# A change to a kernel

A Trainium2 kernel in raw Bass. Each change is traced through the code before it is run; then its result is given, and at the end why.

## The inputs

From the reference program:

~~~python
D_MODEL = 1024
BATCH = 1
SEQ = 512
DEPTH = 2
N_MIXERS = 2
N_GLA_LAYERS = (DEPTH + 1) // 2
N_SWA_LAYERS = DEPTH // 2
GLA_HEADS = 4
GLA_DK = D_MODEL // 2
GLA_DV = D_MODEL
GLA_HK = GLA_DK // GLA_HEADS
GLA_HV = GLA_DV // GLA_HEADS
GLA_GATE_RANK = 16
GLA_GATE_NORMALIZER = 16.0
GLA_CHUNK = 64
GLA_IN = 2 * GLA_DK + 2 * GLA_DV + GLA_GATE_RANK
SWA_HEAD_DIM = 64
SWA_Q_HEADS = D_MODEL // SWA_HEAD_DIM
SWA_GROUP = 8
SWA_KV_HEADS = SWA_Q_HEADS // SWA_GROUP
SWA_WINDOW = 128
SWA_BLOCK = SWA_WINDOW
SWA_IN = (SWA_Q_HEADS + 2 * SWA_KV_HEADS) * SWA_HEAD_DIM
D_FF = 4 * D_MODEL
NORM_EPS = 1e-6
POOL_WINDOWS = (2, 4, 8, 16)
POOL_GROUP = D_MODEL // 8
POOL_WIDTH = POOL_GROUP * len(POOL_WINDOWS)
SSM_D_INNER = D_MODEL
SSM_HEAD_DIM = 64
SSM_HEADS = SSM_D_INNER // SSM_HEAD_DIM
SSM_GROUPS = 2
SSM_STATE = 128
SSM_CONV = 4
SSM_CHUNK = 128
SSM_CONV_DIM = SSM_D_INNER + 2 * SSM_GROUPS * SSM_STATE
EVEN_IN = POOL_WIDTH + SSM_D_INNER + SSM_CONV_DIM + SSM_HEADS
def setup_inputs(seed=0):
    out = dict(first_inputs(seed))
    for name, value in second_inputs(seed + 1).items():
        if name != "x":
            out[name + "_2"] = value
    return out
def setup_inputs(seed=0):
    import zlib
    import numpy as np
    out = dict(_drawn_inputs(seed))
    spreads = {}
    factors = {'gla_b_gate_up': 8.0,
     'swa_sinks': 7.274,
     'pool_scale_2': 3.714,
     'conv_b_2': 8.0,
     'd_skip_2': 8.0,
     'ssm_norm_w_2': 4.522,
     'q_norm_w_2': 8.0,
     'kv_norm_w_2': 5.023,
     'fgate_b_2': 29.944}
    for name, (base, spread) in spreads.items():
        noise = np.random.default_rng([zlib.crc32(name.encode()), seed]).standard_normal(out[name].shape)
        drawn = base * np.exp(spread * noise) if base else spread * noise
        out[name] = __import__('jax').numpy.asarray(drawn.astype(out[name].dtype))
    for name, factor in factors.items():
        out[name] = (out[name] * factor).astype(out[name].dtype)
    return out
~~~

## The kernel

This version passes the check below. Parts that the changes do not touch are left out, as marked.

~~~python
import itertools
from contextlib import ExitStack
from dataclasses import dataclass
import numpy as np
import concourse.bass as bass
from concourse import mybir
F32 = mybir.dt.float32
F32R = mybir.dt.float32r
U32 = mybir.dt.uint32
BF16 = mybir.dt.bfloat16
ALU = mybir.AluOpType
ACT = mybir.ActivationFunctionType
AX = mybir.AxisListType.X
P = 128
T = 512
NT = 4
D = 1024
NEG = -1.0e30
ALPHA = 4.0 ** 0.25
NS = 6
HEAD = 6
TAIL = 6
RW = 512
# ... lines 24 to 33 stand in the diff
    k = np.zeros((P, NCONST), np.float32)
    k[:, C_ID:C_ID + P] = s == c
    k[:, C_TRIB:C_TRIB + P] = (s <= c) & (s // 64 == c // 64)
    k[:, C_TRI:C_TRI + P] = s <= c
    k[:, C_ONE:C_ONE + P] = 1.0
    k[:, C_NEGM:C_NEGM + P] = np.where(s <= c, 0.0, NEG)
    j = np.arange(2 * P)[None, :]
    k[:, C_SWA:C_SWA + 2 * P] = np.where((j > s) & (j <= s + P), 0.0, NEG)
    k[:, C_PW:C_PW + 16] = -0.5
# ... lines 43 to 61 left out
        self.sem, self.n, self.at = sem, 0, {}
    def tick(self, *key, by=1):
        self.n += by
        if key:
            self.at[key] = self.n
        return by
# ... lines 68 to 72 left out
    def wait_ge(self, sig, *key):
        value = sig.n if not key else sig.at[key] if self.counted else sig.at.get(key, 0)
        if self.passed.get(sig, 0) < value:
            self.passed[sig] = value
            self.e.wait_ge(sig.sem, value)
# ... lines 78 to 83 left out
def program(nc, d, out):
    with ExitStack() as ctx:
# ... lines 86 to 98 left out
        AH = sb("AH", [P, 8, T], F32R)
        al_off = base[0]
        AL = sb("AL", [P, 8, T], F32R)
        WH = sb("WH", [P, NS, RW], F32R)
        WL = sb("WL", [P, NS, RW], F32R)
        WS = sb("WS", [P, NS, RW])
        CK = sb("CK", [P, NCONST])
        VC = sb("VC", [P, NV])
        ROWS = sb("ROWS", [P, NR_])
        ST = sb("ST", [P, 256])
        JUNK = sb("JUNK", [P, D])
        SM = sb("SM", [P, 3, 4, 8])
# ... lines 111 to 122 left out
        PS = [ctx.enter_context(nc.psum_tensor(f"PS{i}", [P, 512], F32)) for i in range(8)]
# ... lines 124 to 132 left out
        IDENT = CK[:, C_ID:C_ID + P]
# ... lines 134 to 158 left out
        sKH = take("KH", [P, 2, T], F32R)
        sKL = take("KL", [P, 2, T], F32R)
        sV = take("V", [P, NT, P])
        sS = take("S", [P, 6, 512])
        sPT = take("PT", [P, 4, 512])
# ... lines 164 to 200 left out
        mm = Sig(ctx.enter_context(nc.semaphore("matmul_done")))
        sc = Sig(ctx.enter_context(nc.semaphore("scalar_done")))
        ve = Sig(ctx.enter_context(nc.semaphore("vector_done")))
# ... lines 204 to 212 left out
        BA, BB = [0, 1, 2, 3], [4, 5, 6, 7]
        AHL = [(AH[:, k, :], AL[:, k, :]) for k in range(8)]
# ... lines 215 to 217 left out
        def cols(w, c0, n):
            return lambda kc: [(0, n, w[kc * P:(kc + 1) * P, c0:c0 + n])]
        def row(ap, n):
            return ap.rearrange("(o n) -> o n", o=1).broadcast_to((P, n))
        def vcol(c):
            return VC[:, c:c + 1]
# ... lines 224 to 238 left out
        def weight_in(e, w, i):
# ... lines 240 to 244 left out
            for c, n, ap, *inner in stream[i]:
# ... lines 246 to 248 left out
                elif len(ap.shape) == 3:
                    dst = dst.rearrange("p (a b) -> p a b", a=ap.shape[1])
                e.dma_start(dst, ap).then_inc(landed[s].sem, landed[s].tick(i, by=16))
        def weight_hi(e, w, i):
# ... lines 253 to 258 left out
            e.activation(WH[:, s, 0:n], WS[:, s, 0:n], ACT.Copy).then_inc(hi.sem, hi.tick(i))
        def weight_lo(e, w, i):
# ... lines 261 to 263 left out
            w.wait_ge(hi, i)
            if i in beside:
                e.tensor_tensor(blocks(WH[:, s, 0:384])[:, :, 32:48], blocks(WS[:, s, 0:384])[:, :, 32:48],
                                blocks(WH[:, s, 0:384].bitcast(F32))[:, :, 32:48], ALU.subtract).then_inc(lo.sem, lo.tick(i))
                return
            e.tensor_tensor(WL[:, s, 0:n], WS[:, s, 0:n], WH[:, s, 0:n].bitcast(F32),
                            ALU.subtract).then_inc(lo.sem, lo.tick(i))
        def weight_steps(put, e, w, name, nk, k0=0):
# ... lines 272 to 278 stand in the diff
            i0 = first[name]
            def one(kc, m, weight, x, cs=slice(0, T), start=False, stop=False):
                s, n, b = (i0 + kc) % NS, width(i0 + kc), banks[m]
# ... lines 282 to 293 stand in the diff
                one(kc, m, WL, xh)
                return one(kc, m, WH, xl, stop=kc == nk - 1)
            def count(kc):
                n = width(i0 + kc)
                return (n + mw - 1) // mw if kind == "F" else NT
            k0 = 0
            if head is not None:
                k0 = HEAD
                for half in range(2):
                    if half:
                        head()
                    cs = slice(256 * half, 256 * half + 256) if kind == "F" else slice(0, T)
                    ms = range(count(0)) if kind == "F" else (2 * half, 2 * half + 1)
                    for kcs in (range(HEAD - 2), range(HEAD - 2, HEAD)):
                        for kc in kcs:
                            w.wait_ge(hi, i0 + kc)
                            for at in ready(kc, half, False):
                                w.wait_ge(*at)
                            for m in ms:
                                if kc == 0 and held.get(banks[m]):
                                    w.wait_ge(*held[banks[m]])
                                one(kc, m, WH, xs[kc][0], cs, start=kc == 0 and (kind == "T" or half == 0))
                        for kc in kcs:
                            for at in ready(kc, half):
                                w.wait_ge(*at)
                            for m in ms:
                                one(kc, m, WH, xs[kc][1], cs)
                for kc in range(HEAD):
                    w.wait_ge(lo, i0 + kc)
                    for m in range(count(kc)):
                        q = one(kc, m, WL, xs[kc][0])
                    q.then_inc(mm.sem, mm.tick("used", i0 + kc))
                yield HEAD - 1
            k1 = nk - tail
            for kc in range(k0, k1):
                w.wait_ge(lo, i0 + kc)
                for half in range(2):
                    for at in ready(kc, half):
                        w.wait_ge(*at)
                n = count(kc)
                turns = [(kc, m) for m in range(n)]
                if late and kc < 2:
                    turns = ([(0, 0), (0, 1)], [(1, 0), (1, 1), (0, 2), (0, 3), (1, 2), (1, 3)])[kc]
                for k, m in turns:
                    if k == 0 and held.get(banks[m]):
                        w.wait_ge(*held[banks[m]])
                    q = three(k, m)
                    if k == nk - 1:
                        q.then_inc(mm.sem, mm.tick("done", name, m))
                    elif m == n - 1:
                        q.then_inc(mm.sem, mm.tick("used", i0 + k))
# ... lines 345 to 351 stand in the diff
                        for at in ready(kc, half):
                            w.wait_ge(*at)
                    if kc == 0 and held.get(banks[m]):
                        w.wait_ge(*held[banks[m]])
# ... lines 356 to 362 stand in the diff
        def narrow(e, w, name, src, b, xs, ready, held):
            if name not in first:
                first[name] = i = len(stream)
                rows = src[:, :].rearrange("(k p) c -> p k c", p=P)
                stream.append([(0, 384, rows[:, :, 3072:3088], 0), (0, 384, rows[:, :, 3056:3088], 16),
                               (384, 80, src[0:P, 0:80])])
                beside.add(i)
            i = first[name]
            w.wait_ge(lo, i)
            w.wait_ge(*held[b])
            for kc in range(8):
                for half in range(2):
                    for at in ready(kc, half):
                        w.wait_ge(*at)
                for x in xs[kc]:
                    q = e.matmul(PS[b][:, :], WH[:, i % NS, 48 * kc:48 * kc + P], x, start=kc == 0 and x is xs[0][0],
                                 stop=kc == 7 and x is xs[7][1])
            q.then_inc(mm.sem, mm.tick("done", name, 0))
            mm.name("used", i)
        def run(steps):
            for _ in steps:
                pass
        def pe_feat(e, w, name, src, toks, half, banks, held):
            for j in range(4):
                b = banks[j]
                if held.get(b):
                    w.wait_ge(*held[b])
                for c in range(2):
                    for t in range(2):
                        w.wait_ge(*toks(2 * half + t))
                        q = e.transpose(PS[b][:, (2 * c + t) * P:(2 * c + t + 1) * P], src(2 * half + t, 2 * j + c), IDENT)
                q.then_inc(mm.sem, mm.tick("feat", name, half, j))
                held[b] = (ve, "feat", name, half, 2 * j + 1)
        def act_feat(e, w, name, half, banks, gain, free, js=range(4)):
            hs = slice(256 * half, 256 * half + 256)
            for j in js:
# ... lines 399 to 405 left out
                else:
                    w.wait_ge(ve, "vecs")
                    for c in range(2):
                        e.activation(AH[:, 2 * j + c, hs], p[:, 256 * c:256 * c + 256], ACT.Copy,
                                     scale=vcol(gain + 2 * j + c)).then_inc(sc.sem, sc.tick("feat", name, half, j))
        def dve_feat(e, w, name, half, banks, gain, free, js=range(4)):
            hs = slice(256 * half, 256 * half + 256)
            for j in js:
# ... lines 414 to 417 left out
                if gain is None:
                    e.tensor_tensor(AL[:, 2 * j:2 * j + 2, hs], p[:, :].rearrange("p (c n) -> p c n", c=2),
                                    AH[:, 2 * j:2 * j + 2, hs].bitcast(F32), ALU.subtract).then_inc(
                                        ve.sem, ve.tick("feat", name, half, 2 * j))
                    ve.name("feat", name, half, 2 * j + 1)
                else:
                    for c in range(2):
                        k = 2 * j + c
                        e.scalar_tensor_tensor(AL[:, k, hs], p[:, 256 * c:256 * c + 256], vcol(gain + k),
                                               AH[:, k, hs].bitcast(F32), ALU.mult, ALU.subtract).then_inc(
                                                   ve.sem, ve.tick("feat", name, half, k))
        def feats(name):
            return lambda kc, half, rest=True: [(ve, "feat", name, half, kc) if rest else (sc, "feat", name, half, kc // 2)]
# ... lines 431 to 444 left out
        def pe_rms_close(e, w, name, wsrc, nk, xs, ready, held, evict="sum", head=None):
# ... lines 446 to 498 left out
        def act_rms_close(e, w, name, nk, other, gain, normed, free, head=None):
# ... lines 500 to 513 left out
            late = weight_steps(weight_hi, e, w, name + ".1", nk, nk - TAIL)
# ... lines 515 to 525 left out
        def dve_rms_close(e, w, name, other, w_row, wtok, gain, normed, free, head=None):
# ... lines 527 to 583 left out
        def dve_ln_put(e, w, name, t, cg, b, scale):
            o = X[:, t, cg * 512:(cg + 1) * 512]
            w.wait_ge(mm, "done", f"{name}.{cg}", t)
            if scale == 1.0:
                w.wait_ge(ve, "part", name, t, cg)
# ... lines 589 to 628 left out
        def act_ln_close(e, w, name, nk, b1, free, last=False):
            yield from weight_steps(weight_hi, e, w, name + ".0", nk)
            run(weight_steps(weight_hi, e, w, name + ".1", nk - TAIL))
            late = weight_steps(weight_hi, e, w, name + ".1", nk, nk - TAIL)
# ... lines 633 to 653 left out
        def pe_mlp(e, w, name, layer, ready, held, mid):
            up, down = d["mlp_w_up"][layer], d["mlp_w_down"][layer]
            for half in range(2):
                for g in range(4):
                    b = BA if g % 2 else BB
                    part = f"{name}.up{half}{g}"
                    run(gemm(e, w, part, "F", cols(up, half * 2048 + g * 512, 512), 8, AHL, b, ready, held,
                             head=mid if half + g == 0 else None))
# ... lines 662 to 672 left out
        def act_mlp(e, w, name, gain, normed, head):
            for half in range(2):
                for g in range(4):
                    b = BA if g % 2 else BB
                    part = f"{name}.up{half}{g}"
# ... lines 678 to 680 left out
                    for m in range(4):
                        n = half * 16 + g * 4 + m
                        k, j = n % 2, g * 4 + m
                        w.wait_ge(mm, "done", part, m)
# ... lines 685 to 694 left out
                for cg in range(2):
                    b = BA if cg else BB
                    run(weight_steps(weight_hi, e, w, f"{name}.dn{cg}", 16))
                    for t in range(NT):
                        w.wait_ge(mm, "done", f"{name}.dn{cg}", t)
                        e.activation(Y[:, t, cg * 512:(cg + 1) * 512], PS[b[t]][:, :], ACT.Copy).then_inc(
                            sc.sem, sc.tick("part", name, t, cg))
        def mlp_part(name):
            return lambda t, cg: (Y[:, t, cg * 512:(cg + 1) * 512], (sc, "part", name, t, cg))
        def dve_mlp(e, w, name, w_row, wtok, gain, normed, head):
            for half in range(2):
                for g in range(4):
                    if half + g == 0:
                        head()
                    for m in range(4):
# ... lines 710 to 715 left out
                        e.tensor_tensor(HL[:, j, :], HT[:, k, :], HH[:, j, :].bitcast(F32), ALU.subtract).then_inc(
# ... lines 717 to 730 left out
        def pe_ffn(e, w, name, layer, o, ready, held, mid):
            wg, wu, wd = d["ffn_w_gate_2"][layer], d["ffn_w_up_2"][layer], d["ffn_w_down_2"][layer]
            sets = itertools.cycle(ffn_banks(o))
            for part, (g0, g1) in enumerate(FFN):
                for g in range(g0, g1):
                    b = next(sets)
                    def src(kc, g=g):
# ... lines 738 to 744 left out
                src = lambda cg: cols(wd[g0 * 256:g1 * 256, :], cg * 512, 512)
# ... lines 746 to 812 left out
                            ve.sem, ve.tick("part", name, t, cg))
# ... lines 814 to 845 left out
        def pe_gla(e, w, held):
# ... lines 847 to 859 left out
                            mm.sem, mm.tick("vecs"))
# ... lines 861 to 937 left out
            def outputs(t):
                k = t % 2
                for h in range(4):
# ... lines 941 to 944 left out
                    q = e.matmul(PS[b][:, oc], gAT[:, k, h, :], Y[:, t, h * 256:(h + 1) * 256], start=True, stop=t == 0,
                                 skip_group_check=True)
                    if t:
                        w.wait_ge(ve, "state", t - 1, 3)
                        q = e.matmul(PS[b][:, oc], gQX[:, h, t, 0:P], gS[:, h, :], start=False, stop=True,
                                     skip_group_check=True)
# ... lines 951 to 977 left out
        def act_gla(e, w):
# ... lines 979 to 1075 left out
            act_rms_close(e, w, "gla.out", 8, None, V_MLPPRE, True, [(mm, "done", "gla.out.1", 3)],
                          head=lambda: act_feat(e, w, "gla.o", 1, gD, None, []))
        def dve_gla(e, w):
# ... lines 1079 to 1090 left out
            w.wait_ge(mm, "vecs")
            e.tensor_copy(VC[:, :], PS[BB[0]][:, 0:NV]).then_inc(ve.sem, ve.tick("vecs"))
# ... lines 1093 to 1100 left out
            w.wait_ge(ld["rows"], 0)
            e.tensor_scalar(NSINK[:, :], ROWS[:, R_SINK:R_SINK + 16], -1.0, None, ALU.mult).then_inc(
# ... lines 1103 to 1108 left out
            e.tensor_tensor(gWG[64:80, :], gE[2][64:80, :], gWG[64:80, :].bitcast(F32), ALU.subtract).then_inc(
# ... lines 1110 to 1114 left out
            e.tensor_tensor(gRK[32:48, :], PS[gB[0]][0:16, :], gRK[0:16, :].bitcast(F32), ALU.subtract).then_inc(
                ve.sem, ve.tick("rank"))
            for t in range(NT):
                w.wait_ge(mm, "gate", t)
                e.tensor_tensor(gLA[:, t, :], PS[gA[t]][:, :], ROWS[:, R_BG:R_BG + 512], ALU.add).then_inc(
                    ve.sem, ve.tick("gate", t))
            for t in range(NT):
                w.wait_ge(sc, "ln", t)
                e.scalar_tensor_tensor(gLA[:, t, :], gLA[:, t, :], 0.0, gLN[:, t, :], ALU.min, ALU.subtract).then_inc(
                    ve.sem, ve.tick("loga", t))
            for h in range(4):
# ... lines 1126 to 1130 left out
                e.tensor_tensor(gE[j[2]].rearrange("p (n c) -> p n c", c=64),
                                gBL[:, 0, h, :].rearrange("p (n o) -> p n o", o=1).broadcast_to((P, 8, 64)), b3,
                                ALU.subtract).then_inc(ve.sem, ve.tick("tocome", h))
# ... lines 1134 to 1146 left out
                e.tensor_tensor(ka, gKX[:, h, :, 64:128], dec[:, :, 1:2].broadcast_to((P, NT, 64)), ALU.mult).then_inc(
# ... lines 1148 to 1177 left out
            def normed(t):
                w.wait_ge(po, "grstd", t)
                for h in range(4):
                    e.scalar_tensor_tensor(Y[:, t, h * 256:(h + 1) * 256],
                                           PS[gOUT[h]][:, (h % 2) * 256:(h % 2) * 256 + 256], ST[:, 84 + h:85 + h],
                                           ROWS[:, R_GN:R_GN + 256], ALU.mult, ALU.mult).then_inc(
# ... lines 1184 to 1289 left out
        def pe_attention(e, w, A, held, steps):
            n, name = A.n, A.name
            for u in steps:
# ... lines 1293 to 1328 left out
                if 0 <= v < n:
# ... lines 1330 to 1339 left out
                    for i in range(0, H, per):
                        for kb in range(nk):
                            for par in range(2):
                                o = PS[b][64 * par:64 * par + 64, (c + i) * P:(c + i + per) * P]
                                q = e.matmul(o.rearrange("p (h n) -> p h n", h=per), G.v(2 * (c + i) + par, kb),
                                             p4[par][:, i:i + per, kb, :], start=kb == 0, stop=kb == nk - 1,
                                             skip_group_check=True)
# ... lines 1347 to 1351 left out
        def act_attention(e, w, A, steps):
            n, name = A.n, A.name
            for u in steps:
                G = A.ends(u - 4)
                if G is not None:
                    w.wait_ge(mm, "pv", name, u - 4)
                    for at in A.free:
                        w.wait_ge(*at)
                    e.activation(AH[:, G.c:G.c + 4, G.t * P:(G.t + 1) * P],
                                 PS[A.ob + G.i % 2][:, :].rearrange("p (c n) -> p c n", c=4), ACT.Copy).then_inc(
                                     sc.sem, sc.tick("put", name, G.i))
                v = u - 2
                if 0 <= v < n:
                    for par in range(2):
                        if A.copier(v, par) is not sc:
                            continue
                        o = A.turned(v, par)
                        w.wait_ge(mm, "turned", name, v, par)
                        if v >= 2:
                            w.wait_ge(mm, "pv", name, v - 2)
                        e.activation(o, PS[A.tb + par][:, 0:o.shape[1]], ACT.Copy).then_inc(
                            sc.sem, sc.tick("turned", name, v, par))
                if u < n:
                    G, c, H = A.pairs[u]
                    W, gs, b = G.W, G.i % 3, A.sb + 2 * (u % 2)
                    for par in range(2):
                        S = A.scores(u, par)
                        w.wait_ge(ve, "negmax", name, u, par)
                        if u >= 3:
                            w.wait_ge(mm, "turned", name, u - 3, par)
                        for i in range(H):
                            h = 2 * (c + i) + par
                            e.activation(S[:, i * W:(i + 1) * W], PS[b + par][:, i * W:(i + 1) * W], ACT.Exp,
                                         bias=SM[:, gs, 1, h:h + 1], scale=G.scale,
                                         accum_out=SM[:, gs, 2, h:h + 1]).then_inc(sc.sem, sc.tick("exp", name, u, par))
                    if G.sink is not None:
                        w.wait_ge(ve, "sink", name, u)
                        e.activation(A.stats(u, 3), A.stats(u, 3), ACT.Exp).then_inc(sc.sem, sc.tick("sink", name, u))
        def dve_attention(e, w, A, steps):
            n, name = A.n, A.name
            for u in steps:
                if u < n:
                    G, c, H = A.pairs[u]
                    b = A.sb + 2 * (u % 2)
                    for par in range(2):
                        src = PS[b + par][:, 0:H * G.W].rearrange("p (h w) -> p h w", h=H)
                        w.wait_ge(mm, "score", name, u, par)
                        if G.sink is not None:
                            e.tensor_reduce(A.stat(u, 0, par), src, AX, ALU.max).then_inc(ve.sem, ve.tick("max", name, u))
                        else:
                            e.tensor_reduce(A.stat(u, 1, par), src, AX, ALU.max, negate=True).then_inc(
# ... lines 1403 to 1421 left out
                if 0 <= x < n:
                    sums = A.stats(x, 2)
                    if A.pairs[x][0].sink is not None:
# ... lines 1425 to 1431 left out
                    for par in range(2):
                        if A.divider(par) is ve:
                            divide(e, A, x, par, ve)
                G = A.ends(u - 4)
                if G is not None:
                    c, ts = slice(G.c, G.c + 4), slice(G.t * P, (G.t + 1) * P)
                    w.wait_ge(sc, "put", name, G.i)
                    e.tensor_tensor(AL[:, c, ts], PS[A.ob + G.i % 2][:, :].rearrange("p (c n) -> p c n", c=4),
                                    AH[:, c, ts].bitcast(F32), ALU.subtract).then_inc(ve.sem, ve.tick("put", name, G.i))
        def divide(e, A, x, par, done):
            G, c, H = A.pairs[x]
            p3 = A.scores(x, par).rearrange("p (h w) -> p h w", h=H)
            r = A.stat(x, 2, par).rearrange("p (h o) -> p h o", o=1).broadcast_to((P, H, G.W))
            e.tensor_tensor(p3, p3, r, ALU.mult).then_inc(done.sem, done.tick("prob", A.name, x, par))
        def pool_attention(e, w, A, pairs):
            for x in pairs:
                w.wait_ge(ve, "prob", A.name, x, 0)
                divide(e, A, x, 1, po)
        sw = d["swa_w_in"][0]
        def swa_group(t, kv):
# ... lines 1452 to 1464 stand in the diff
            run(gemm(e, w, "swa.q0", "F", cols(sw, 0, 512), 8, AHL, BB, feats("mlp0"), held,
# ... lines 1466 to 1488 stand in the diff
            return GB[:, 2, cg * 512:(cg + 1) * 512], (ld["gains1"], 0)
        def act_swa(e, w):
            act_feat(e, w, "mlp0", 1, BA, V_MIXPRE + 8, [])
            w.wait_ge(ve, "vecs")
            def q_out(g, ms=range(4)):
                for m in ms:
                    c = 4 * g + m
                    w.wait_ge(mm, "done", f"swa.q{g}", m)
                    for z in range(2):
                        r = slice(64 * z, 64 * z + 64)
                        e.activation(sQ[r, 2 * c + z, :], PS[(BB, BA)[g][m]][r, :], ACT.Identity,
# ... lines 1500 to 1521 stand in the diff
            load(e, "gains1", (GB[:, 0, :], row(d["ln_mix_post"][1], D)), (GB[:, 1, :], row(d["ln_mlp_post"][1], D)),
                 (GB[:, 2, :], row(d["swa_b_out"][0], D)))
            act_rms_close(e, w, "swa.out", 8, swa_bias, V_MLPPRE + 8, True, [(mm, "done", "swa.out.1", 3)])
        def dve_swa(e, w):
            dve_feat(e, w, "mlp0", 1, BA, V_MIXPRE + 8, [])
            def q_rest(g, ms=range(4)):
                for c in [4 * g + m for m in ms]:
                    w.wait_ge(sc, "swa.q", c)
                    for z in range(2):
                        r, o = slice(64 * z, 64 * z + 64), slice(64 - 64 * z, 128 - 64 * z)
                        e.scalar_tensor_tensor(sQ[o, 2 * c + z, :], PS[(BB, BA)[g][c % 4]][r, :],
# ... lines 1533 to 1561 stand in the diff
                    next(late, None)
            pool_rms_close(e, w, "swa.out", 8, True)
        def act_log1p(e, w, name, z, t1, u, ln):
            w.wait_ge(ve, name, "z")
            e.activation(t1, z, ACT.Abs).then_inc(sc.sem, sc.tick(name, "abs"))
            w.wait_ge(sc, name, "abs")
            e.activation(t1, t1, ACT.Exp, scale=-1.0).then_inc(sc.sem, sc.tick(name, "exp"))
            w.wait_ge(ve, name, "rest")
            e.activation(ln, u, ACT.Ln).then_inc(sc.sem, sc.tick(name, "ln"))
        def dve_log1p(e, w, name, t1, u, dd, ln):
# ... lines 1572 to 1576 left out
            e.tensor_tensor(dd, t1, dd, ALU.subtract).then_inc(ve.sem, ve.tick(name, "rest"))
# ... lines 1578 to 1585 left out
        eA, eB = BB, BA
        eX0 = eA[1:] + eA[:1]
        DTF = [eDT[:, j, :] for j in range(10)]
        DT = [a.rearrange("p (t e) -> p t e", t=NT) for a in DTF]
        U = TB[:, :, :].rearrange("p a (b n) -> p (a b) n", b=2)
        ACC = [eACC0, eACC1]
        EXS = [(ePH[:, k, :], ePL[:, k, :]) for k in range(4)] + AHL
# ... lines 1593 to 1612 left out
        def pe_even(e, w, held):
            run(gemm(e, w, "ev.u", "T", cols(ew, 0, 512), 8, AHL, eA, feats("mlp1"), held,
                     head=lambda: pe_feat(e, w, "mlp1", x_tile, lambda t: (ve, "x", "mlp1", t), 1, BA, held)))
# ... lines 1616 to 1676 left out
            for kc in gemm(e, w, "ev.x0", "F", cols(ew, 1536, 512), 8, AHL, eX0, feats("mlp1"), held,
                           late=True):
# ... lines 1679 to 1687 left out
            def xs_tokens(c):
# ... lines 1689 to 1693 left out
                q.then_inc(mm.sem, mm.tick("xs", c))
# ... lines 1695 to 1707 left out
            def decay_rows():
# ... lines 1709 to 1713 left out
                q.then_inc(mm.sem, mm.tick("rows"))
# ... lines 1715 to 1739 left out
            def seg(u):
                b = eA[2 + u % 2]
                w.wait_ge(*held[b])
                w.wait_ge(ve, "rows")
# ... lines 1744 to 1746 left out
                e.matmul(PS[b][:, :], PAIR[:, u:u + 1].broadcast_to((96, P)), eAR[:, :], start=True, stop=False,
                         skip_group_check=True)
                e.matmul(PS[b][:, :], MB[:, 2 * P:3 * P], MB[:, 3 * P:7 * P], start=False, stop=True,
                         skip_group_check=True).then_inc(mm.sem, mm.tick("seg", u))
# ... lines 1751 to 1764 left out
            for u in range(2, 18):
# ... lines 1766 to 1775 left out
                w.wait_ge(ve, "xs", 3 + 4 * (v // 8))
# ... lines 1777 to 1793 left out
        def act_even(e, w):
# ... lines 1795 to 1799 left out
            def pool_mix(g):
                w.wait_ge(mm, "mix", g)
                e.activation(ePH[:, g, :], PS[eA[g]][:, :], ACT.Copy, scale=vcol(V_PSC + g)).then_inc(
# ... lines 1803 to 1807 left out
            def taps(c):
# ... lines 1809 to 1811 left out
                elif c < 8:
                    w.wait_ge(mm, "xs", c - 4)
                e.activation(eCV[:, c % 4, :], PS[conv_bank(c)][:, :], ACT.Identity, bias=vcol(V_CB + c),
                             scale=vcol(V_CW + 36 + c)).then_inc(sc.sem, sc.tick("tap", c))
# ... lines 1816 to 1824 left out
            for kc in weight_steps(weight_hi, e, w, "ev.x0", 8):
# ... lines 1826 to 1833 left out
                elif kc == 3:
                    act_log1p(e, w, "softplus", DTF[0], DTF[1], DTF[2], DTF[4])
                    e.activation(ST[:, 140:156], ROWS[:, R_ALOG:R_ALOG + 16], ACT.Exp).then_inc(sc.sem, sc.tick("a"))
# ... lines 1837 to 1849 left out
            def z_cols(cg, banks):
                for t in range(NT):
                    w.wait_ge(mm, "done", f"ev.z{cg}", t)
                    w.wait_ge(ve, "x", "mlp1", t)
                    e.activation(Y[:, t, cg * 512:(cg + 1) * 512], PS[banks[t]][:, :], ACT.Silu).then_inc(
                        sc.sem, sc.tick("z", t, cg))
            z_cols(0, eA)
            def decay(u):
# ... lines 1858 to 1865 left out
                for t in range(NT):
                    e.activation(l_buf(u)[:, t, :], PS[eA[2 + u % 2]][:, t * P:(t + 1) * P], ACT.Exp,
                                 bias=DT[6][:, t, u:u + 1]).then_inc(sc.sem, sc.tick("l", u))
            for kc in weight_steps(weight_hi, e, w, "ev.z1", 6):
                if kc == 1:
                    w.wait_ge(mm, "rows")
                    w.wait_ge(sc, "rows0")
                    e.activation(eAR[0:16, :], PS[eA[3]][0:16, :], ACT.Copy).then_inc(sc.sem, sc.tick("rows"))
# ... lines 1874 to 1901 left out
        def dve_even(e, w):
# ... lines 1903 to 1913 left out
            def pool_mix(g):
                w.wait_ge(sc, "mix", g)
                e.scalar_tensor_tensor(ePL[:, g, :], PS[eA[g]][:, :], vcol(V_PSC + g), ePH[:, g, :].bitcast(F32), ALU.mult,
                                       ALU.subtract).then_inc(ve.sem, ve.tick("mix", g))
# ... lines 1918 to 1965 left out
                e.tensor_tensor(pair(eXS[:, :, cs]), p4, dt, ALU.mult).then_inc(ve.sem, ve.tick("xs", c))
# ... lines 1967 to 1975 left out
                ve.sem, ve.tick("rows"))
# ... lines 1977 to 2093 left out
        F = [oF[:, j, :].rearrange("p (t e) -> p t e", t=NT) for j in range(4)]
# ... lines 2095 to 2098 left out
        def causal_group(fox, t):
# ... lines 2100 to 2103 left out
            def gate(e, w, o, h):
                w.wait_ge(ve, "frow")
                e.matmul(o, PAIR[:, h:h + 1].broadcast_to((96, P)), oFR[:, 0:W], start=False, stop=False,
                         skip_group_check=True)
# ... lines 2108 to 2120 left out
        def pe_odd(e, w, held):
# ... lines 2122 to 2124 left out
            run(gemm(e, w, "odd.l", "T", lsrc, 8, AHL, oB1, feats("ffn0"), held,
                     head=lambda: pe_feat(e, w, "ffn0", x_tile, lambda t: (ve, "x", "ffn0", t), 1, BB, held)))
# ... lines 2127 to 2191 left out
            def kv(z):
# ... lines 2193 to 2218 left out
        def act_odd(e, w):
# ... lines 2220 to 2247 left out
            for kc in weight_steps(weight_hi, e, w, "odd.v", 8):
                if kc in LAT:
                    c, b = LAT[kc]
                    w.wait_ge(mm, "lat", c)
                    e.activation(AH[:, c, :], PS[b][:, :], ACT.Copy, scale=vcol(V_QN + c if c < 4 else V_KN + c - 4)).then_inc(
# ... lines 2253 to 2281 left out
        def dve_odd(e, w):
# ... lines 2283 to 2291 left out
            e.scalar_tensor_tensor(oF[:, 0, :], oF[:, 0, :], 0.0, oF[:, 1, :], ALU.min, ALU.subtract).then_inc(
# ... lines 2293 to 2300 left out
            e.scalar_tensor_tensor(oFR[32:40, :], PS[oB1[1]][0:8, :], -1.0, oFR[0:8, :].bitcast(F32), ALU.mult,
                                   ALU.subtract).then_inc(ve.sem, ve.tick("frow"))
# ... lines 2303 to 2321 left out
            for c, b in LAT.values():
                w.wait_ge(sc, "latf", c)
                e.scalar_tensor_tensor(AL[:, c, :], PS[b][:, :], vcol(V_QN + c if c < 4 else V_KN + c - 4),
                                       AH[:, c, :].bitcast(F32), ALU.mult, ALU.subtract).then_inc(ve.sem, ve.tick("latf", c))
# ... lines 2326 to 2380 left out
            pe_feat(e, w, "mlp0", y_tile, hn("mlp0"), 0, BA, held)
# ... lines 2382 to 2447 left out
        for engine in (tensor, scalar, vector, gpsimd, sync):
# ... lines 2449 to 2467 left out
_INS = ["x", "ln_mix_pre", "ln_mix_post", "ln_mlp_pre", "ln_mlp_post", "gla_w_in", "gla_w_gate_up", "gla_b_gate_up",
        "gla_g_norm", "gla_w_out", "swa_w_in", "swa_b_in", "swa_sinks", "swa_w_out", "swa_b_out", "mlp_w_up",
        "mlp_w_down", "even_w_in_2", "pool_w_2", "pool_scale_2", "conv_w_2", "conv_b_2", "dt_bias_2", "a_log_2",
# ... lines 2471 to 2473 left out
def kernel(**inputs):
    import numpy as _np
    import concourse.bacc as _bacc
    from concourse import mybir as _mybir
    from concourse.bass_utils import run_bass_kernel_spmd as _run
    nc = _bacc.Bacc("TRN2", target_bir_lowering=False, num_devices=1)
    arrays, d = {}, {}
    k_const, k_band, k_rope = shape_constants()
# ... lines 2482 to 2492 stand in the diff
    for name, a in given:
        arrays[f"in_{name}_dram"] = a
        d[name] = nc.dram_tensor(f"in_{name}_dram", a.shape, _mybir.dt.from_np(a.dtype), kind="ExternalInput").ap()
    out = nc.dram_tensor("out_0_dram", (1, T, D), _mybir.dt.float32, kind="ExternalOutput").ap()
    program(nc, d, out)
    r = _run(nc, [arrays], core_ids=[0])
    return r.results[0]["out_0_dram"]
~~~

## The check

Each version is built for the chip and then run in the instruction-level simulator with its race detector on. The run must end, and the outputs must be finite and agree with the reference within bounds. A version can fail by a data race, a semaphore race, a deadlock, NaN or inf, wrong values, a read of memory that it has not written, or a refusal by the build. The simulator fills memory that was never written with NaN and refuses most reads of bytes that still belong to an earlier tile.

## Change 1, to the kernel above

~~~diff
--- before.py
+++ after.py
@@ -24,10 +24,10 @@
 ROOM = 72704
 C_ID, C_PW, C_TRIB, C_TRI, C_ONE, C_NEGM, C_SWA = 0, 128, 144, 272, 400, 528, 656
 NCONST = 912
-V_MIXPRE, V_MLPPRE, V_BQ, V_BK, V_PSC, V_CW, V_CB, V_SN, V_QN, V_KN = 0, 16, 32, 40, 42, 46, 94, 106, 114, 118
+V_MIXPRE, V_MLPPRE, V_BQ, V_BK, V_BV, V_PSC, V_CW, V_CB, V_SN, V_QN, V_KN = 0, 16, 32, 40, 41, 42, 46, 94, 106, 114, 118
 NV = 120
-R_BG, R_GN, R_BV, R_SINK, R_DTB, R_ALOG, R_DSK, R_FB = 0, 512, 768, 896, 912, 928, 944, 960
-NR_ = 968
+R_BG, R_GN, R_SINK, R_DTB, R_ALOG, R_DSK, R_FB = 0, 512, 768, 784, 800, 816, 832
+NR_ = 840
 def shape_constants():
     i = np.arange(P)
     s, c = i[:, None], i[None, :]
@@ -272,7 +272,7 @@
             for kc in range(k0, nk):
                 put(e, w, first[name] + kc + NS)
                 yield kc
-        def gemm(e, w, name, kind, src, nk, xs, banks, ready, held, mw=P, head=None, tail=0, one_bank=False, late=False):
+        def gemm(e, w, name, kind, src, nk, xs, banks, ready, held, mw=P, head=None, tail=0, late=False):
             if name not in first:
                 first[name] = len(stream)
                 stream.extend(src(kc) for kc in range(nk))
@@ -282,12 +282,11 @@
                 if kind == "F":
                     return e.matmul(PS[b][0:mw, cs], weight[:, s, m * mw:(m + 1) * mw], x[:, cs], start=start, stop=stop,
                                     skip_group_check=head is not None)
-                c = m * n if one_bank else 0
-                return e.matmul(PS[b][:, c:c + n], x[:, m * P:(m + 1) * P], weight[:, s, 0:n], start=start, stop=stop,
-                                skip_group_check=head is not None or one_bank)
+                return e.matmul(PS[b][:, 0:n], x[:, m * P:(m + 1) * P], weight[:, s, 0:n], start=start, stop=stop,
+                                skip_group_check=head is not None)
             def three(kc, m):
                 xh, xl = xs[kc]
-                one(kc, m, WH, xh, start=kc == 0 and (m == 0 or not one_bank))
+                one(kc, m, WH, xh, start=kc == 0)
                 if kind == "F":
                     one(kc, m, WH, xl)
                     return one(kc, m, WL, xh, stop=kc == nk - 1)
@@ -345,7 +344,7 @@
                 if kc == nk - 1:
                     mm.name("used", i0 + kc)
                 yield kc
-            for m in range(NT if tail else 0):
+            for m in range(count(k1) if tail else 0):
                 for kc in range(k1, nk):
                     w.wait_ge(lo, i0 + kc)
                     for half in range(2):
@@ -356,7 +355,7 @@
                     q = three(kc, m)
                     if kc == nk - 1:
                         q.then_inc(mm.sem, mm.tick("done", name, m))
-                    elif m == NT - 1:
+                    elif m == count(kc) - 1:
                         q.then_inc(mm.sem, mm.tick("used", i0 + kc))
             if tail:
                 mm.name("used", i0 + nk - 1)
@@ -1452,13 +1451,15 @@
             W = P if t == 0 else 2 * P
             k0 = max(0, t - 1)
             def score(e, w, o, h, first):
-                w.wait_ge(ve, "swa.k", 1)
+                w.wait_ge(ve, "swa.k", kv)
+                w.wait_ge(ve, "swa.q", 4 * kv + 3)
                 q, ks = sQ[:, 8 * kv + h, t * P:(t + 1) * P], slice(k0 * P, k0 * P + W)
                 e.matmul(o, q, sKH[:, kv, ks], start=first, stop=False, skip_group_check=True)
                 e.matmul(o, q, sKL[:, kv, ks], start=False, stop=False, skip_group_check=True)
             return Group(t, 4 * kv, W, W, score, lambda h, kb: sV[:, k0 + kb, kv * 64:kv * 64 + 64], scale=0.125, sink=8 * kv, shared=True)
         SWA = Attention("swa", [swa_group(t, kv) for kv in range(2) for t in range(NT)], [sS[:, j, :] for j in range(6)],
-                        [sPT[:, j, :] for j in range(4)], [(mm, "done", "swa.v", 3)], True, 4, 0, 2, (ve, "swa.v"))
+                        [sPT[:, j, :] for j in range(4)], [(mm, "done", "swa.q1", 3)], True, 4, 0, 2, (ve, "swa.v"))
+        sVF = sS[:, 5, :]
         def hn(name):
             return lambda t: (ve, "hn", name, t)
         def pe_swa(e, w, held):
@@ -1466,23 +1467,25 @@
                      head=lambda: pe_feat(e, w, "mlp0", y_tile, hn("mlp0"), 1, BA, held)))
             for m in range(4):
                 held[BB[m]] = (ve, "swa.q", m)
-            def ksrc(kc):
-                r = slice(kc * P, (kc + 1) * P)
-                return [(64 * j, 64, sw[r, 1024 + 64 * (j // 2):1088 + 64 * (j // 2)]) for j in range(4)]
-            run(gemm(e, w, "swa.k", "F", ksrc, 8, AHL, BA[2:4], feats("mlp0"), held))
-            for m in range(2):
-                held[BA[2 + m]] = (ve, "swa.k", m)
-            run(gemm(e, w, "swa.q1", "F", cols(sw, 512, 512), 8, AHL, BA, feats("mlp0"), held, late=True))
+            run(gemm(e, w, "swa.kv", "F", cols(sw, 1024, 256), 8, AHL, BA[2:4], feats("mlp0"), held, tail=4))
+            held[BA[2]] = (ve, "swa.k", 1)
+            held[BA[3]] = (sc, "swa.vf")
+            def value_tokens():
+                b = BB[3]
+                w.wait_ge(*held[b])
+                w.wait_ge(sc, "swa.vf")
+                for t in range(NT):
+                    q = e.transpose(PS[b][:, t * P:(t + 1) * P], sVF[:, t * P:(t + 1) * P], IDENT)
+                q.then_inc(mm.sem, mm.tick("swa.v"))
+                held[b] = (ve, "swa.v")
+            for kc in gemm(e, w, "swa.q1", "F", cols(sw, 512, 512), 8, AHL, BA, feats("mlp0"), held, tail=4, late=True):
+                if kc == 1:
+                    value_tokens()
+                elif kc in (2, 3):
+                    pe_attention(e, w, SWA, held, [kc - 2])
             for m in range(4):
                 held[BA[m]] = (ve, "swa.q", 4 + m)
-            w.wait_ge(ve, "swa.q", 3)
-            pe_attention(e, w, SWA, held, range(2))
-            for kc in gemm(e, w, "swa.v", "T", cols(sw, 1152, 128), 8, AHL, [BA[3]] * 4, feats("mlp0"), held, one_bank=True):
-                if kc == 5:
-                    pe_attention(e, w, SWA, held, [2])
-            held[BA[3]] = (ve, "swa.v")
-            w.wait_ge(ve, "swa.q", 6)
-            pe_attention(e, w, SWA, held, range(3, SWA.n + 3))
+            pe_attention(e, w, SWA, held, range(2, SWA.n + 3))
             pe_rms_close(e, w, "swa.out", lambda cg: cols(d["swa_w_out"][0], cg * 512, 512), 8, AHL, SWA.features(), held)
             pe_feat(e, w, "swa.out", y_tile, hn("swa.out"), 0, BA, held)
         def swa_bias(t, cg):
@@ -1500,22 +1503,25 @@
                                      bias=VC[r, V_BQ + c:V_BQ + c + 1]).then_inc(sc.sem, sc.tick("swa.q", c))
             run(weight_steps(weight_hi, e, w, "swa.q0", 8))
             q_out(0)
-            run(weight_steps(weight_hi, e, w, "swa.k", 8))
-            for m in range(2):
-                w.wait_ge(mm, "done", "swa.k", m)
-                e.activation(sKH[:, m, :], PS[BA[2 + m]][:, :], ACT.Identity, bias=vcol(V_BK + m)).then_inc(
-                    sc.sem, sc.tick("swa.k", m))
-            run(weight_steps(weight_hi, e, w, "swa.q1", 8))
-            q_out(1, [3, 0])
-            act_attention(e, w, SWA, [0])
-            q_out(1, [1])
-            act_attention(e, w, SWA, [1])
-            late = weight_steps(weight_hi, e, w, "swa.v", 8)
-            next(late)
-            next(late)
-            q_out(1, [2])
+            run(weight_steps(weight_hi, e, w, "swa.kv", 4))
+            w.wait_ge(mm, "done", "swa.kv", 0)
+            for g in range(2):
+                r = slice(64 * g, 64 * g + 64)
+                for z in (g, 1 - g):
+                    e.activation(sKH[64 * z:64 * z + 64, g, :], PS[BA[2]][r, :], ACT.Identity,
+                                 bias=VC[r, V_BK:V_BK + 1]).then_inc(sc.sem, sc.tick("swa.k", g, z))
+            w.wait_ge(mm, "done", "swa.kv", 1)
+            e.activation(sVF, PS[BA[3]][:, :], ACT.Identity, bias=vcol(V_BV)).then_inc(sc.sem, sc.tick("swa.vf"))
+            run(weight_steps(weight_hi, e, w, "swa.kv", 8, 4))
+            for kc in weight_steps(weight_hi, e, w, "swa.q1", 4):
+                if kc > 1:
+                    act_attention(e, w, SWA, [kc - 2])
+            q_out(1, range(3))
+            late = weight_steps(weight_hi, e, w, "swa.q1", 8, 4)
             for u in range(2, SWA.n + 4):
                 act_attention(e, w, SWA, [u])
+                if u == 2:
+                    q_out(1, [3])
                 if u > 7:
                     next(late, None)
             w.wait_ge(ve, "x", "mlp0", 3)
@@ -1533,29 +1539,27 @@
                                                VC[r, V_BQ + c:V_BQ + c + 1], sQ[r, 2 * c + z, :].bitcast(F32), ALU.add,
                                                ALU.subtract).then_inc(ve.sem, ve.tick("swa.q", c))
             q_rest(0)
-            for m in range(2):
-                w.wait_ge(sc, "swa.k", m)
-                e.scalar_tensor_tensor(sKL[:, m, :], PS[BA[2 + m]][:, :], vcol(V_BK + m), sKH[:, m, :].bitcast(F32), ALU.add,
-                                       ALU.subtract).then_inc(ve.sem, ve.tick("swa.k", m))
+            for g in range(2):
+                r = slice(64 * g, 64 * g + 64)
+                for z in (g, 1 - g):
+                    w.wait_ge(sc, "swa.k", g, z)
+                    e.scalar_tensor_tensor(sKL[64 * z:64 * z + 64, g, :], PS[BA[2]][r, :], VC[r, V_BK:V_BK + 1],
+                                           sKH[r, g, :].bitcast(F32), ALU.add, ALU.subtract).then_inc(
+                                               ve.sem, ve.tick("swa.k", g))
+            w.wait_ge(mm, "swa.v")
+            e.tensor_copy(sV[:, :, :], PS[BB[3]][:, :].rearrange("p (t n) -> p t n", t=NT)).then_inc(
+                ve.sem, ve.tick("swa.v"))
+            dve_attention(e, w, SWA, [0, 1])
+            q_rest(1, range(3))
+            dve_attention(e, w, SWA, [2])
             q_rest(1, [3])
-            dve_attention(e, w, SWA, [0])
-            q_rest(1, [0])
-            dve_attention(e, w, SWA, [1])
-            q_rest(1, [1, 2])
-            dve_attention(e, w, SWA, [2])
-            w.wait_ge(mm, "done", "swa.v", 3)
-            e.tensor_tensor(sV[:, :, :], PS[BA[3]][:, :].rearrange("p (t n) -> p t n", t=NT),
-                            ROWS[:, R_BV:R_BV + P].rearrange("p (o n) -> p o n", o=1).broadcast_to((P, NT, P)),
-                            ALU.add).then_inc(ve.sem, ve.tick("swa.v"))
             dve_attention(e, w, SWA, range(3, SWA.n + 4))
             dve_rms_close(e, w, "swa.out", swa_bias, GB[:, 0, :], (ld["gains1"], 0), V_MLPPRE + 8, True,
                           [(mm, "done", "swa.out.1", 3)])
         def pool_swa(e, w):
-            for part in ("swa.q0", "swa.k", "swa.q1"):
-                run(weight_steps(weight_lo, e, w, part, 8))
-            late = weight_steps(weight_lo, e, w, "swa.v", 8)
-            next(late)
-            next(late)
+            for part, nk in (("swa.q0", 8), ("swa.kv", 8), ("swa.q1", 4)):
+                run(weight_steps(weight_lo, e, w, part, nk))
+            late = weight_steps(weight_lo, e, w, "swa.q1", 8, 4)
             for x in range(SWA.n):
                 pool_attention(e, w, SWA, [x])
                 if x > 7:
@@ -2482,11 +2486,10 @@
     given = [(n, _np.ascontiguousarray(inputs[n])) for n in _INS]
     given += [("k_const", k_const), ("k_band", k_band), ("k_rope", k_rope)]
     bi = inputs["swa_b_in"][0]
-    k0, k1 = bi[1024:1088], bi[1088:1152]
-    vecs = [inputs["ln_mix_pre"], inputs["ln_mlp_pre"], bi[:1024], k0, k0, k1, k1, inputs["pool_scale_2"],
+    vecs = [inputs["ln_mix_pre"], inputs["ln_mlp_pre"], bi, inputs["pool_scale_2"],
             inputs["conv_w_2"], inputs["conv_b_2"], inputs["ssm_norm_w_2"], inputs["q_norm_w_2"],
             inputs["kv_norm_w_2"]]
-    rows = [inputs["gla_b_gate_up"], inputs["gla_g_norm"], bi[1152:1280], inputs["swa_sinks"], inputs["dt_bias_2"],
+    rows = [inputs["gla_b_gate_up"], inputs["gla_g_norm"], inputs["swa_sinks"], inputs["dt_bias_2"],
             inputs["a_log_2"], inputs["d_skip_2"], inputs["fgate_b_2"]]
     given += [("k_vecs", _np.concatenate([_np.ravel(v) for v in vecs]).reshape(NV, P)),
               ("k_rows", _np.concatenate([_np.ravel(v) for v in rows]))]
~~~

### Trace

1. The diff, hunk by hunk.
   - Constants: V_BV=41 is added, R_BV is removed, and the rows shift (SINK 768 to FB 832, NR_=840).
   - gemm: `one_bank` goes; the tail loop uses `count(k1)` instead of NT.
   - swa_group: `score` waits on ve `swa.k`, kv and ve `swa.q`, 4kv+3. The AH release becomes `swa.q1` done 3. `sVF = sS[:, 5, :]` is added.
   - pe_swa: K and V become one feature gemm `swa.kv` (banks 2, 3, tail 4). V is transposed through bank 7. q1 has late and tail 4, with attention steps 0 and 1 inside.
   - act_swa: four half-partition K evictions from bank 2, then V to sVF, then new weight steps.
   - dve_swa: four K remainders from bank 2, a V copy from bank 7, and a new order.
   - pool_swa: new weight steps.
   - kernel: `bi` goes whole into k_vecs and V bias leaves k_rows.

2. Constants. `bi` has 1280 values, ten columns from 32 to 41: Q in 32–39, k0|k1 in 40, V in 41. V_PSC stays 42. Rows: 768+16=784, 800, 816, 832, +8=840. Both layouts match the concatenations. Other uses of R_BV or `one_bank` would lie in lines left out; none is printed.

3. gemm with tail, `swa.kv`. Width 256 and mw=128 give count 2. Main kc 0..3 runs m=0, 1 with `used` at m=1. The tail for m=0 runs kc 4..7 and ticks done 0. For m=1 it ticks used for kc 4, 5, 6 and done 1, and `mm.name("used", i0 + 7)` covers the last. Is start set exactly once per bank? Yes, `start=kc == 0`.

4. Weight ring of six. Let i0 be the first kv weight and i1=i0+8. ACT's first four kv steps put i0+6..i0+9, needing used i0..i0+3. The tail's weights i0+4..i0+7 are therefore all placed before ACT waits on done 0. The remaining steps put i0+10..i0+13 after used i0+4..i0+7. For q1, steps 0..3 put i1+6..i1+9 and the tail needs up to i1+7. Pool's lo follows the same order before its attention loop. The last four puts are `next(late)` calls from u=8 (ACT) and x=8 (Pool). They serve output weights and wait on used i1+4..i1+7, which q1's m=3 supplies. No cycle appears.

5. q1 with late. kc=0 takes (0,0),(0,1); kc=1 takes (1,0),(1,1),(0,2),(0,3),(1,2),(1,3). Bank 2 waits for ve `swa.k`, 1; bank 3 waits for sc `swa.vf`. ACT makes vf after done kv 1, which PE has already issued. This closes.

6. value_tokens after kc=1. Bank 7 waits for ve `swa.q`, 3, and sVF for `swa.vf`. Each transpose turns 128 features × 128 tokens, so `sV[:, t, :]` holds tokens by V columns, bias included. Can exp overwrite sVF early? `A.scores` is not printed. In a six-buffer rotation by pair and parity, slot 5 belongs to u=2. That exp waits for negmax of score 2, which PE issues after the transposes, and matmuls complete in program order by the Trainium skill's TensorE page. An earlier owner of sS is behind PE's done kv, but the overlay lines are left out.

7. Bank 7 again: score u=1 uses banks 6 and 7. `held[b] = (ve, "swa.v")` is set before it, and pe_attention receives `held`. The lines consulting it are left out, so no failure can be rested there.

8. Attention order. DVE does the V copy, steps 0 and 1, q 4..6, step 2, then q 7. ACT does step 2 before `q_out(1, [3])`. Could turned 0 at step 2 need bank 3, held for q 7? In the earlier code step 2 ran while V accumulated in bank 3, so the turning banks are 0 and 1, and outputs are 2 and 3. Banks 0 and 1 need only q 4 and 5. Score u for kv=1 comes later than q 7's production. No deadlock. AH and AL are overwritten from step 4, after q1 done 3.

9. K values. ACT writes `sKH[64*z:64*z+64, g, :]` from rows 64g, so K_g fills both halves, which the split Q layout wants. `sKH[r, g, :]` is written by the first z=g. DVE's input and scalar share the start quadrant, and only one tensor is in PSUM. ve `swa.k`, g names the second z, so score sees both halves.

10. K access order in bank 2. ACT issues (0,0), (0,1), (1,1), (1,0). (0,0) and (0,1) both read `PS[BA[2]][0:64, :]`. DVE does `w.wait_ge(sc, "swa.k", g, z)` with key (0,0), which is ACT's first increment only, then reads the same rows 0–63 of bank 2. Is anything holding it until ACT's (0,1) read ends? DVE's earlier work is q_rest(0), finished while ACT ran four weight steps and waited for done kv 0. ACT does not wait for DVE between the two activations. So ACT's read for (0,1) and DVE's first read are unordered and meet in quadrants 0 and 1 of one bank. The same happens for g=1: DVE's read after (1,1) meets ACT's read for (1,0).

11. Is a read against a read harmless? The Trainium skill's PSUM page says any two engines on one bank and quadrant at the same time raise PSUM_COLLISION, ScalarE read with VectorE read included, with wrong data. The earlier idiom avoids it: q_out ticks `sc.tick("swa.q", c)` for both z under one key, so DVE's wait covers the second. The old K code used one activation per bank. The new key with z drops that cover. Whether the simulator reports a read-read meeting is not shown.

12. Weighing. Indices, ring and data flow close. The open place is bank 2, where ACT's second K eviction and DVE's first remainder are unordered on the same bank and quadrants. The forecast is a PSUM bank conflict, with real doubt because both accesses are reads.

Verdict before the run: it fails with a data race (chance of passing: 45 in 100).

### Result

The version failed with a data race.

~~~text
PsumBankConflict: PSUM bank conflict (core 0): DVE READ(PS2) and the earlier Activation READ(PS2) both use PSUM bank 2, partitions 0-31, and nothing orders them: the earlier instruction is Activation instruction #452 and engine DVE is only synchronized with Activation instructions through #451.
Prior Instruction I-13803 : ACT Activation out=[dt.float32r@s_KH_81_set+65536:[[1024, 64], [1, 512]]] in=[dt.float32@PS2_set:[[512, 64], [1, 512]], dt.float32@VC_55_set+40:[[120, 64], [1, 1]], 1, 0] func=ActivationFunctionType.Identity  update:S[scalar_done]++1
Current Instruction I-17085 : DVE TensorScalarPtr wait:S[scalar_done]>=236 out=[dt.float32r@s_KL_82_set:[[1024, 64], [1, 512]]] in=[dt.float32@PS2_set:[[512, 64], [1, 512]], dt.float32@VC_55_set+40:[[120, 64], [1, 1]], dt.float32@s_KH_81_set:[[1024, 64], [1, 512]]] op0=AluOpType.add reverse0=False op1=AluOpType.subtract reverse1=False apply_transpose=False is_tensor_scalar_addr=False is_scalar_tensor_tensor=True is_tensor_tensor_scan=False negate_second_output=False  update:S[vector_done]++1
~~~

## Trying a fix

Step 10 found this. DVE waits for `scalar_done` 236, which covers Activation through #451, the `(0, 0)` eviction. Activation #452 is the `(0, 1)` eviction, reading the same rows of `PS2`. One key per `g`, ticked last by the second `z`, must cover both reads; `g` = 1 needs it too.

~~~diff
--- before.py
+++ after.py
@@ -1510,5 +1510,5 @@
                 for z in (g, 1 - g):
                     e.activation(sKH[64 * z:64 * z + 64, g, :], PS[BA[2]][r, :], ACT.Identity,
-                                 bias=VC[r, V_BK:V_BK + 1]).then_inc(sc.sem, sc.tick("swa.k", g, z))
+                                 bias=VC[r, V_BK:V_BK + 1]).then_inc(sc.sem, sc.tick("swa.k", g))
             w.wait_ge(mm, "done", "swa.kv", 1)
             e.activation(sVF, PS[BA[3]][:, :], ACT.Identity, bias=vcol(V_BV)).then_inc(sc.sem, sc.tick("swa.vf"))
@@ -1543,5 +1543,5 @@
                 r = slice(64 * g, 64 * g + 64)
                 for z in (g, 1 - g):
-                    w.wait_ge(sc, "swa.k", g, z)
+                    w.wait_ge(sc, "swa.k", g)
                     e.scalar_tensor_tensor(sKL[64 * z:64 * z + 64, g, :], PS[BA[2]][r, :], VC[r, V_BK:V_BK + 1],
                                            sKH[r, g, :].bitcast(F32), ALU.add, ALU.subtract).then_inc(
~~~

DVE's first read for each `g` now follows both ACT reads of that half of bank 2. While DVE reads rows 0-63, ACT may read rows 64-127, which are other quadrants. No count changes, and ACT waits for nothing new, so no cycle arises. The remaining risk is a fault hidden behind this one: the earlier owner of `sVF`, or bank 7 between the V copy and score 1, whose governing lines are left out. Passing is the likelier outcome. Chance of passing: 80 in 100.

The patched version passed the check.

The run confirms that one key per `g` orders both reads of bank 2 before DVE's first one, at both `g`; the patched version was not run on a chip. It cures the fault and gives up only the unsafe overlap. The forecast's "No count changes" holds for increments, but the awaited counts move: 236 becomes 237 for `g` = 0.

## Why change 1 failed

The rule is in the Trainium skill's PSUM page: a ScalarE read and a VectorE read of one bank and quadrant at once raise `PSUM_COLLISION`, and the readers mostly get wrong data. Before the change one activation evicted each K bank, so the single wait on `swa.k`, m covered ACT's whole use of it. A chip would be harmed where the two reads overlap in time (not run).

The trace in hindsight. The trace's forecast was right, and step 10 decided it. Step 11's doubt, whether the simulator reports a read against a read, is settled: it does.

Step 10's "finished while ACT ran four weight steps" is a timing guess the finding does not need. Step 6's slot for u=2 and the earlier owner of sS, and step 7's use of `held`, rest on left-out lines; the patched version keeps those places unchanged and passes the check, which settles nothing about the chip. The chance of 45 was too high, since step 11 cited a page that counts reads against reads.

To carry over. When one PSUM eviction is split into several instructions under separate semaphore keys, check that any other engine's access to the same bank and quadrants is ordered, before or after, against each of them that touches those quadrants. The PSUM page's collision rule covers reads against reads.
